# A change to a kernel

A Trainium2 kernel in Tile. Each change is traced through the code before it is run; then its result is given, and at the end why.

## The inputs

From the reference program:

~~~python
D_MODEL = 1024
BATCH = 1
SEQ = 512
DEPTH = 2
N_A_LAYERS = DEPTH // 2
N_B_LAYERS = DEPTH - N_A_LAYERS
GDN_HEADS = 8
GDN_DK = 128
GDN_DV = 128
GDN_QK_WIDTH = GDN_HEADS * GDN_DK
GDN_V_WIDTH = GDN_HEADS * GDN_DV
GDN_CONV = 4
GDN_CHUNK = 64
GDN_IN_WIDTH = 2 * GDN_QK_WIDTH + 2 * GDN_V_WIDTH + 2 * GDN_HEADS
FOX_HEADS = 16
FOX_HD = 64
FOX_WIDTH = FOX_HEADS * FOX_HD
FOX_QBLOCK = 128
KV_WIDTH = 2 * FOX_WIDTH + FOX_HEADS
D_FF = int(math.ceil(8 * D_MODEL / 3 / 256) * 256)
RMS_EPS = 1e-6
kernel_name = "yoco_gdn_fox_hybrid"
_drawn_inputs = setup_inputs
def setup_inputs(seed: int = 0) -> dict:
    key = jax.random.key(seed)
    ks = jax.random.split(key, 20)
    f32 = jnp.float32
    def w(k, shape, fan_in):
        return jax.random.normal(k, shape, f32) * (fan_in ** -0.5)
    def gain(k, shape):
        return 1.0 + 0.1 * jax.random.normal(k, shape, f32)
    x = jax.random.normal(ks[0], (BATCH, SEQ, D_MODEL), f32)
    a_init = jax.random.uniform(ks[9], (N_A_LAYERS, GDN_HEADS), f32, 1.0, 16.0)
    dt = jnp.exp(jax.random.uniform(ks[10], (N_A_LAYERS, GDN_HEADS), f32, math.log(1e-3), math.log(0.1)))
    return {
        "x": x,
        "pre_mix_norm": gain(ks[1], (DEPTH, D_MODEL)),
        "post_mix_norm": gain(ks[2], (DEPTH, D_MODEL)),
        "pre_ffn_norm": gain(ks[3], (DEPTH, D_MODEL)),
        "post_ffn_norm": gain(ks[4], (DEPTH, D_MODEL)),
        "w_ffn_in": w(ks[5], (DEPTH, D_MODEL, 2 * D_FF), D_MODEL),
        "w_ffn_out": w(ks[6], (DEPTH, D_FF, D_MODEL), D_FF),
        "gdn_w_in": w(ks[7], (N_A_LAYERS, D_MODEL, GDN_IN_WIDTH), D_MODEL),
        "gdn_conv": w(ks[8], (N_A_LAYERS, GDN_CONV, 2 * GDN_QK_WIDTH + GDN_V_WIDTH), GDN_CONV),
        "gdn_a_log": jnp.log(a_init),
        "gdn_dt_bias": dt + jnp.log(-jnp.expm1(-dt)),
        "gdn_out_norm": gain(ks[11], (N_A_LAYERS, GDN_DV)),
        "gdn_w_out": w(ks[12], (N_A_LAYERS, GDN_V_WIDTH, D_MODEL), GDN_V_WIDTH),
        "kv_norm": gain(ks[13], (D_MODEL,)),
        "w_kv": w(ks[14], (D_MODEL, KV_WIDTH), D_MODEL),
        "b_forget": 2.0 + 0.5 * jax.random.normal(ks[15], (FOX_HEADS,), f32),
        "fox_w_q": w(ks[16], (N_B_LAYERS, D_MODEL, FOX_WIDTH), D_MODEL),
        "fox_w_o": w(ks[17], (N_B_LAYERS, FOX_WIDTH, D_MODEL), FOX_WIDTH),
    }
def setup_inputs(seed=0):
    import zlib
    import numpy as np
    out = dict(_drawn_inputs(seed))
    spreads = {}
    factors = {}
    for name, (base, spread) in spreads.items():
        noise = np.random.default_rng([zlib.crc32(name.encode()), seed]).standard_normal(out[name].shape)
        drawn = base * np.exp(spread * noise) if base else spread * noise
        out[name] = __import__('jax').numpy.asarray(drawn.astype(out[name].dtype))
    for name, factor in factors.items():
        out[name] = (out[name] * factor).astype(out[name].dtype)
    return out
~~~

## The kernel

This version passes the check below. Parts that the changes do not touch are left out, as marked.

~~~python
from contextlib import ExitStack
import numpy as np
import concourse.bass as bass
import concourse.tile as tile
from concourse import mybir
from concourse._compat import with_exitstack
from concourse.tensor_handle import DRamTensorHandle, PSumTensorHandle, SBTensorHandle
F32 = mybir.dt.float32
F32R = mybir.dt.float32r
BF16 = mybir.dt.bfloat16
AF = mybir.ActivationFunctionType
ALU = mybir.AluOpType
AX = mybir.AxisListType
P = 128
T = 512
D = 1024
KT = D // P
NC = T // P
GH = 8
FH = 16
DFF = 2816
FT = DFF // P
EPS = 1e-6
NEG = -1e30
ORDERED = {mybir.EngineType.PE, mybir.EngineType.DVE, mybir.EngineType.Activation, mybir.EngineType.Pool,
           mybir.EngineType.SP}
SLACK = 0.1
NEVER = 1e9
class Tile:
    def __init__(self, tag, index, pool, shape, dt, name, kw):
        self.tag, self.index, self.name, self.tile = tag, index, name, None
        self.before, self.last, self.cells, self.uses, self.first = None, None, {}, [], None
        space = str(pool.space)
        handle = PSumTensorHandle if bass.MemoryType.PSUM in space else DRamTensorHandle if bass.MemoryType.DRAM in space else SBTensorHandle
        self.proto = handle(name, shape, dt).ap()
        self.make = lambda: pool.tile(shape, dt, name=name, **kw)
    def real(self):
        if self.tile is None:
            self.tile = self.make()
        return self.tile
class View:
    def __init__(self, tensor, steps, proto):
        self.tensor, self.steps, self.proto = tensor, steps, proto
    def __getattr__(self, name):
        if name in ("rearrange", "bitcast", "unsqueeze", "broadcast_to"):
            return lambda *a, **k: View(self.tensor, (*self.steps, (name, a, k)), getattr(self.proto, name)(*a, **k))
        return getattr(self.proto, name)
    def __getitem__(self, key):
        return View(self.tensor, (*self.steps, ("__getitem__", (key,), {})), self.proto[key])
    def real(self):
        v = self.tensor.real()
        for name, a, k in self.steps:
            v = getattr(v, name)(*a, **k)
        return v
    def cells(self):
        (row, n), *dims = self.proto.ap
        key = (self.proto.offset, self.proto.ap, self.proto.dtype)
        if key not in CELLS:
            b = 2 if self.proto.dtype == BF16 else 4
            at = np.zeros(1, int) + self.proto.offset % row
            for step, count in dims:
                at = (at[:, None] + step * np.arange(count)[None]).reshape(-1)
            cols = np.unique(at * b // 128)
            p0 = self.proto.offset // row
            CELLS[key] = [(q, int(c)) for q in range(p0 // 32, (p0 + n - 1) // 32 + 1) for c in cols]
        return CELLS[key]
CELLS = {}
class Item:
    def __init__(self, eng, call, op, args, kw, plan):
        self.eng, self.call, self.op, self.args, self.kw = eng, call, op, args, kw
        self.on = "SP" if op == "dma_start" else eng
        self.busy, self.late, self.shares, self.outs, self.ins, self.grid = plan.noted
        self.step = plan.step
    def issue(self):
        real = lambda v: v.real() if isinstance(v, View) else v
        self.call(*[real(v) for v in self.args], **{k: real(v) for k, v in self.kw.items()})
class Group:
    def __init__(self, index, item):
        self.index, self.on, self.items, self.busy = index, item.on, [item], item.busy
        self.late, self.shares, self.grid = item.late, item.shares, item.grid
        self.before, self.after = {}, {}
def change(old, new):
    if None in (old, new) or old == new:
        return 0.0
    return 0.09 if new[0] and not old[0] else 0.05 if old[1:] != new[1:] else 0.0
class Plan:
    def __init__(self):
        self.free = dict.fromkeys(("PE", "DVE", "ACT", "POOL", "SP"), 0.0)
        self.written, self.read = {}, {}
        self.base, self.tags, self.bufs, self.held = {}, {}, {}, set()
        self.shared, self.finish, self.grid = [], 0.0, None
        self.items, self.step = [], 0
    def now(self):
        return self.free["PE"]
    def idle_until(self, t):
        self.free["PE"] = max(self.free["PE"], t)
    def engine(self, eng, name):
        plan = self
        class Planned:
            def __getattr__(self, op):
                def emit(*args, **kw):
                    plan.note(name, op, args, kw)
                    plan.items.append(Item(name, getattr(eng, op), op, args, kw, plan))
                return emit
        return Planned()
    def tile(self, tag, bufs, pool, shape, dt, name):
        names = self.tags.setdefault(tag or name, [])
        self.bufs[tag or name] = bufs
        assert len(names) < bufs or names[-bufs].name not in self.held, (tag, names[-bufs].name)
        at = 0.0
# ... lines 111 to 121 left out
    def parts(ap):
        row, *dims = ap.ap
        lo = ap.offset % row[0] if row[0] else ap.offset
        hi = lo + sum(max(0, step) * (n - 1) for step, n in dims)
        return range(lo // P, hi // P + 1)
    def hold(self, t, on=True):
        (self.held.add if on else self.held.discard)(t.tensor.name)
    def drop(self, t):
        self.read[t.tensor.name] = {0: 0.0}
    def slot(self, tag):
        names = self.tags.get(tag, [])
        bufs = self.bufs.get(tag, 0)
        if len(names) < bufs or not bufs:
            return 0.0
        old = names[-bufs].name
        if not self.read.get(old) or old in self.held:
            return NEVER
        return max(v for d in (self.written, self.read) for v in d.get(old, {}).values())
    def ready(self, *aps):
        t = 0.0
        for ap in aps:
            name = ap.tensor.name
            d = self.written.get(name, {})
            t = max([t, self.base.get(name, 0.0)] + [d.get(i, 0.0) for i in self.parts(ap)])
        return t
# ... lines 147 to 150 left out
        psum = any(bass.MemoryType.PSUM in str(a.space) for a in ins)
# ... lines 152 to 244 left out
        same = g and it.on == "PE" == g.on and it.step == g.items[-1].step and it.grid == g.grid
# ... lines 246 to 252 left out
        def after(other, lat):
            if other is not g:
                follow[other] = max(follow.get(other, -1.0), lat)
# ... lines 256 to 314 left out
        at, e = best
# ... lines 316 to 341 left out
def ordered(items):
# ... lines 343 to 355 left out
    SCH=(groups,start)
    return sorted(groups, key=lambda g: (start[g], g.index)), start
ROUNDS = 4
STAY = 0.0
LOG = []
# ... lines 361 to 381 left out
):
    nc = tc.nc
    plan = Plan()
    PE, DVE, ACT, POOL, SP = (
# ... lines 386 to 388 left out
    def pool(name, bufs=1, **kw):
        return ctx.enter_context(tc.tile_pool(name=name, bufs=bufs, **kw))
# ... lines 391 to 395 left out
    kpool = pool("work")
    spool = pool("small")
    psum = pool("psum", space=bass.MemoryType.PSUM)
    dram = pool("dram", space=bass.MemoryType.DRAM)
    counter = [0]
    def nm(s):
        counter[0] += 1
        return f"{s}_{counter[0]}"
    def t2(tag, bufs, dt=F32, p=None):
        return plan.tile(tag, bufs, (p or kpool), [P, T], dt, nm(tag))
    def a_tile():
        return t2("a", 8, p=apool)
    def w_tile():
        return t2("w", 8)
    def h_pair(dt=F32R):
        return plan.tile("h", 8, hpool, [P, 2, T], dt, nm("h"))
    def b_pair(dt=F32R):
        return plan.tile("b", 23, bpool, [P, 2, T], dt, nm("b"))
    def small(shape, tag, bufs, dt=F32):
        return plan.tile(tag, bufs, spool, shape, dt, nm(tag))
    def bank(tag, bufs):
        return plan.tile(tag, bufs, psum, [P, T], F32, nm(tag))
    def prj():
        return bank("prj", 3)
    def mid():
        return bank("mid", 2)
    def sm():
        return bank("sm", 2)
    def obank():
        return bank("ob", 1)
    def f(ap):
        return ap.bitcast(F32)
    def ck(c, n=P):
        return slice(c * n, (c + 1) * n)
    cst_sb = plan.tile(None, 1, const, [P, 2, P], F32, "cst_sb")
# ... lines 431 to 433 left out
    gains_sb = plan.tile(None, 1, const, [P, gains.shape[1]], F32, "gains_sb")
    heads_sb = plan.tile(None, 1, const, [P, 32], F32, "heads_sb")
    conv_sb = plan.tile(None, 1, const, [P, 24, 4], F32, "conv_sb")
    def gain(i, kt):
        return gains_sb[:, i * KT + kt : i * KT + kt + 1]
    PRE_MIX, POST_MIX, PRE_FFN, POST_FFN, KVN = 0, 2, 4, 6, 8
    onorm = gains_sb[:, 9 * KT : 9 * KT + 1]
    identb = plan.tile(None, 1, const, [P, P], BF16, "identb")
    negb = plan.tile(None, 1, const, [P, P], BF16, "negb")
    negq = plan.tile(None, 1, const, [P, P], BF16, "negq")
    SLR = plan.tile(None, 1, const, [P, P], F32R, "SLR")
    ones = plan.tile(None, 1, const, [P, P], F32, "ones")
    mhalf = plan.tile(None, 1, const, [P, NC], F32, "mhalf")
    phalf = plan.tile(None, 1, const, [P, NC], F32, "phalf")
    junk0 = plan.tile(None, 1, const, [P, 1], F32, "junk0")
# ... lines 449 to 451 left out
    def signal(name, after=0.0):
        signals[name] = max(plan.now(), current[0][5], plan.finish)
    def spawn(gen, prio=0.0):
        tasks.append([prio, len(tasks), plan.now(), gen, (), 0.0])
# ... lines 456 to 470 left out
        live = tasks
# ... lines 472 to 501 left out
    def land(pieces=1):
        i = len(landed)
        src, n, _, cols, _, _ = seq[i]
        t = plan.tile("wf", 4, wpool, [P, KT, P], F32, nm("wf"))
        landed.append(t)
        step = n // pieces
        return [lambda k=k: SP.dma_start(out=t[:, k : k + step, :cols], in_=src[:, k : k + step])
                for k in range(0, n, step)]
    def halve(pieces=1, act=ACT, dve=None):
# ... lines 511 to 515 left out
        else:
            hi = plan.tile("wh", 4, wpool, [P, KT, P], F32R, nm("wh"))
# ... lines 518 to 520 left out
        elif not thin:
            lo = plan.tile("wl", 4, wpool, [P, KT, P], F32R, nm("wl"))
# ... lines 523 to 530 left out
        def piece(k):
            a, h, l = (w[:, k : k + step, :cols] for w in (t, hi, lo))
            act.activation(h, a, AF.Copy)
            (dve or eng).tensor_tensor(out=l, in0=a, in1=f(h), op=ALU.subtract)
# ... lines 535 to 537 left out
    def landing():
        while len(landed) < min(used[0] + 5 + AHEAD, len(ready) + 4, len(seq)):
            for go in land():
                go()
    def next_halves():
        i = len(ready)
        landing()
        late = plan.free["DVE"] - plan.now()
        slow = late > 4.0 and used[0] < i and "n0.rs0" in signals
        for go in halve(dve=POOL if slow else DVE):
            go()
        landing()
        signal(f"half{i}")
    def halver():
        while len(ready) < len(seq):
            i = len(ready)
            if seq[i][5]:
                yield ("#b",)
            elif len(ring) > 3:
                yield (f"left{ring[-4]}",)
            yield (lambda: 0.0 if used[0] >= i else min(plan.free["DVE"], plan.free["POOL"]) - 0.4,)
            if len(ready) == i:
                next_halves()
    def calm(x=0.3):
        return lambda: plan.free["DVE"] - x
    def unit():
        i = used[0]
        used[0] += 1
        while len(ready) <= i:
            next_halves()
        landing()
        return ready[i]
    def spent(hi, n):
        i = index[hi.tensor.name]
        left[i] -= n
        if not left[i]:
            signals[f"left{i}"] = plan.now()
    MM = 0.216
    def product(ps, w, k, xp, first, last, tok=slice(0, T)):
        hi, lo = w
        PE.matmul(ps, lhsT=hi[:, k], rhs=xp[:, 0, tok], start=first, stop=False)
        PE.matmul(ps, lhsT=lo[:, k], rhs=xp[:, 0, tok], start=False, stop=False)
        PE.matmul(ps, lhsT=hi[:, k], rhs=xp[:, 1, tok], start=False, stop=last)
        spent(hi, tok.stop - tok.start)
    def thin_product(ps, w, k, xp):
        for i in range(2):
            PE.matmul(ps[0:32], lhsT=w[:, k], rhs=xp[:, i], start=k == 0 and i == 0, stop=k == KT - 1 and i == 1)
        spent(w, T)
    def products(ps, w, h, n=KT, first=True, last=True, tok=slice(0, T)):
        for k in range(n):
            yield (max(plan.base[ps.tensor.name], plan.ready(w[0][:, k], w[1][:, k], h[k][:, 0, tok], h[k][:, 1, tok])),)
            product(ps, w, k, h[k], first and k == 0, last and k == n - 1, tok)
    def split(pair, src):
        ACT.activation(pair[:, 0], src, AF.Copy)
        DVE.tensor_tensor(out=pair[:, 1], in0=src, in1=f(pair[:, 0]), op=ALU.subtract)
    HALF = (slice(0, T // 2), slice(T // 2, T))
    def accumulate(acc, src, k, tok, act=ACT, dve=DVE):
        sq = w_tile() if k else acc
        act.activation(sq[:, tok], src, AF.Square)
        if k:
            dve.tensor_tensor(out=acc[:, tok], in0=acc[:, tok], in1=sq[:, tok], op=ALU.add)
    def token_sums(ps, src, chunks):
        for c in chunks:
            PE.matmul(ps[:, c : c + 1], lhsT=src[:, ck(c)], rhs=ones[:, 0:1], start=True, stop=True)
    def token_rsqrt(acc, tok, r, use):
# ... lines 603 to 606 left out
        token_sums(ps, acc, cs)
        m = small([P, NC], "tokr", 4)
        DVE.tensor_scalar(out=m[:, sl], in0=ps[:, sl], scalar1=1.0 / D, scalar2=EPS, op0=ALU.mult, op1=ALU.add)
        POOL.tensor_tensor(out=r[:, sl], in0=m[:, sl], in1=mhalf[:, sl], op=ALU.pow)
# ... lines 611 to 615 left out
    def halves_of(x, k, sets, hs, tok, act=ACT, dve=DVE):
        for (g, _), h in zip(sets, hs):
            hi, lo, src = h[k][:, 0, tok], h[k][:, 1, tok], x[k][:, tok]
            act.activation(hi, src, AF.Copy, scale=gain(g, k))
            dve.scalar_tensor_tensor(out=lo, in0=src, scalar=gain(g, k), in1=f(hi), op0=ALU.mult, op1=ALU.subtract)
    class Norm:
        def __init__(self, name, sets):
            self.name, self.sets = name, sets
            self.h = [[alloc() for _ in range(KT)] for _, alloc in sets]
            self.acc, self.rs, self.r = w_tile(), w_tile(), small([P, NC], "tokn", 2)
        def factor(self, i, tok):
            def use(ps):
                ACT.activation(self.rs[:, tok], ps, AF.Copy)
            yield from token_rsqrt(self.acc, tok, self.r, use)
            signal(f"{self.name}.rs{i}")
    def boundary(i, x, mix, acc, g, norm):
        tok = HALF[i]
        r = small([P, NC], "tokp", 2)
        banks = []
        yield from token_rsqrt(acc, tok, r, banks.append)
# ... lines 636 to 649 left out
    def statistics(i, x, norm):
        tok = HALF[i]
        yield (calm(),)
        for k in range(KT):
            accumulate(norm.acc, x[k][:, tok], k, tok)
            yield (calm(),)
        yield from norm.factor(i, tok)
        if len(norm.sets) > 1:
            for k in range(KT):
                yield (calm(),)
                halves_of(x, k, norm.sets[1:], norm.h[1:], tok)
            signal(f"{norm.name}.g{i}")
    def mix_tiles():
        pairs = [b_pair(F32) for _ in range(KT // 2)]
        return [pairs[o // 2][:, o % 2] for o in range(KT)]
    def parts(n):
        return [range(k, min(k + KT, n)) for k in range(0, n, KT)]
# ... lines 667 to 671 left out
        def evac(o, ps, tok):
            if added:
                DVE.tensor_tensor(out=mix[o][:, tok], in0=ps[:, tok], in1=mix[o][:, tok], op=ALU.add)
                accumulate(acc, mix[o][:, tok], o, tok)
            else:
                accumulate(acc, ps[:, tok], o, tok)
                ACT.activation(mix[o][:, tok], ps[:, tok], AF.Copy)
# ... lines 679 to 711 left out
    TAIL = 3
    AHEAD = 3
    def add(w, eng, n=KT, cols=P, thin=False, ahead=False):
        seq.append((w, n, eng, cols, thin, ahead))
    def out_units(w, k0, nk, eng, tail=True):
        def one(o, e=None):
            for r in parts(nk):
                add(w[o][:, k0 + r[0] : k0 + r[-1] + 1], e or eng(), len(r))
        for o in range(KT - TAIL if tail else KT):
            one(o)
        if tail:
            for o in range(KT - TAIL, KT):
                one(o, DVE)
# ... lines 725 to 740 left out
    def set_aside(pss):
        raw = [b_pair(F32) for _ in range((len(pss) + 1) // 2)]
        raw = [raw[i // 2][:, i % 2] for i in range(len(pss))]
        for t, ps in zip(raw, pss):
            ACT.activation(t, ps, AF.Copy)
        return raw
# ... lines 747 to 760 left out
    def token_logits(ps, norm, dst, n=2):
        rows = w_tile()
        m = n * 16
        DVE.tensor_tensor(out=rows[0:m], in0=ps[0:m], in1=norm.rs[0:m], op=ALU.mult)
        yield ("done", "#sm")
        ps = sm()
        for c in range(NC):
            PE.transpose(ps[:, ck(c, m)], rows[0:m, ck(c)], ident[0:m, 0:m])
        part = ps[:, 0 : NC * m].rearrange("p (c i h) -> p c i h", i=n, h=16)
        DVE.tensor_copy(dst, part[:, :, 0])
        if n == 2:
            DVE.tensor_tensor(out=dst, in0=part[:, :, 1], in1=dst, op=ALU.add)
    def sc(name, dt=F32):
        return plan.tile(None, 1, const, [P, NC, GH], dt, name)
    beta, g, eG, eGn, egl, w_t, u_t, q_t = (sc(n) for n in ("beta", "g", "eG", "eGn", "egl", "w_t", "u_t", "q_t"))
    ghl = plan.tile(None, 1, const, [P, 2, NC, GH], F32R, "ghl")
    EG, KA, og = [], [], [None] * GH
    diag = []
    def blocks():
        return b_pair(F32).rearrange("p a (b c) -> p (a b) c", c=32)
    def gates(ps, n0):
        yield ("n0.rs0",)
        ba = small([P, NC, 16], "ba", 1)
        yield from token_logits(ps, n0, ba, 1)
        ealog = small([P, GH], "ealog", 1)
        ACT.activation(ealog, heads_sb[:, 0:8], AF.Exp)
        ta = small([P, NC, GH], "sp", 5)
        DVE.tensor_tensor(
            out=ta, in0=ba[:, :, 8:16], in1=heads_sb[:, 8:16].unsqueeze(1).broadcast_to([P, NC, GH]), op=ALU.add
        )
        softplus_parts(g, ta, lambda: small([P, NC, GH], "sp", 5), ACT, DVE)
        DVE.scalar_tensor_tensor(
            out=g, in0=g, scalar=-1.0, in1=ealog.unsqueeze(1).broadcast_to([P, NC, GH]), op0=ALU.mult, op1=ALU.mult
# ... lines 794 to 802 left out
        ps = sm()
        PE.matmul(ps[:, 0:32], lhsT=U, rhs=gflat, start=True, stop=True)
        PE.matmul(ps[:, 32:64], lhsT=ones, rhs=gflat, start=True, stop=True)
        ACT.activation(eG.rearrange("p c h -> p (c h)"), ps[:, 0:32], AF.Exp)
        DVE.tensor_scalar(out=eGn, in0=eG, scalar1=-1.0, scalar2=None, op0=ALU.mult)
        ACT.activation(egl.rearrange("p c h -> p (c h)"), ps[:, 32:64], AF.Exp)
        Ub = U.unsqueeze(1).unsqueeze(1).broadcast_to([P, 2, NC, P])
        def steps(hd):
            u2 = b_pair()
            DVE.tensor_tensor(
                out=u2.rearrange("p i (c t) -> p i c t", t=P), in0=Ub,
                in1=f(ghl)[:, :, :, hd : hd + 1].broadcast_to([P, 2, NC, P]), op=ALU.mult,
            )
            return u2
        u2 = [steps(0), steps(1)]
        for hd in range(GH):
            if hd % 2 == 0:
                EG.append(b_pair(F32))
            yield ("#mid", plan.ready(u2[hd]))
            ps = mid()
            PE.matmul(ps, lhsT=SLR, rhs=u2[hd][:, 0], start=True, stop=False)
            PE.matmul(ps, lhsT=SLR, rhs=u2[hd][:, 1], start=False, stop=False)
            PE.matmul(ps, lhsT=identb, rhs=negb.unsqueeze(1).broadcast_to([P, NC, P]), start=False, stop=True)
            ACT.activation(EG[hd // 2][:, hd % 2], ps, AF.Exp)
            if hd + 2 < GH:
                u2.append(steps(hd + 2))
        signal("E")
    def conv_taps(ps, rs, i, dst):
        raw = ps
        if rs is not None:
            yield ("#a",)
            raw = a_tile()
            DVE.tensor_tensor(out=raw, in0=ps, in1=rs, op=ALU.mult)
            plan.hold(ps, False)
        ACT.activation(dst, raw, AF.Copy, scale=conv_sb[:, i, 3:4])
        for s in (1, 2, 3):
            yield (calm(),)
            DVE.scalar_tensor_tensor(
                out=dst[:, s:], in0=raw[:, : T - s], scalar=conv_sb[:, i, 3 - s : 4 - s], in1=dst[:, s:],
                op0=ALU.mult, op1=ALU.add,
            )
        plan.hold(ps, False)
    def k_post(hd, ps, rs):
        kT = KA[hd // 2][0][:, hd % 2]
        AT = KA[hd // 2][1][:, hd % 2]
        yield ("n0.rs0",) if rs is not None else (calm(),)
        yield from conv_taps(ps, rs, 8 + hd, kT)
        yield ("E",)
        ACT.activation(kT, kT, AF.Silu)
        yield ("#a",)
        sq = a_tile()
        ACT.activation(sq, kT, AF.Square)
        yield (plan.ready(sq), "#sm")
        ps2 = sm()
        token_sums(ps2, sq, range(NC))
        se = small([P, NC], "se", 2)
        DVE.tensor_scalar(out=se, in0=ps2[:, 0:NC], scalar1=EPS, scalar2=None, op0=ALU.add)
        POOL.tensor_tensor(out=u_t[:, :, hd], in0=se, in1=phalf, op=ALU.pow)
        DVE.reciprocal(out=w_t[:, :, hd], in_=se)
        DVE.tensor_tensor(out=w_t[:, :, hd], in0=w_t[:, :, hd], in1=beta[:, :, hd], op=ALU.mult)
        yield ("#mid",)
        ps = mid()
        for c in range(NC):
            PE.matmul(ps[:, ck(c)], lhsT=kT[:, ck(c)], rhs=kT[:, ck(c)], start=True, stop=True)
        DVE.tensor_tensor(out=AT, in0=ps, in1=EG[hd // 2][:, hd % 2], op=ALU.mult)
        for c in range(NC):
            ACT.activation(AT[:, ck(c)], AT[:, ck(c)], AF.Copy, scale=w_t[:, c, hd : hd + 1])
        for b in range(4):
            rows = slice(b * 32, b * 32 + 32)
            src = AT[rows].rearrange("p (c t) -> p c t", t=P)[:, :, b * 32 : b * 32 + 32]
            dst = diag[0][rows, hd * 4 : hd * 4 + 4]
            if b % 2:
                DVE.tensor_copy(dst, src)
            else:
                ACT.activation(dst, src, AF.Copy)
        signal(f"A{hd}")
    def inverse():
        yield tuple(f"A{hd}" for hd in range(GH))
        A_l = blocks()
        DVE.transpose(A_l.rearrange("p s c -> p c s"), diag[0].rearrange("p g c -> p c g"))
        Tl = blocks()
        DVE.memset(Tl, 0.0)
        DVE.memset(Tl.rearrange("p a b -> p (a b)")[:, 0 : 32 * 32 : 33], 1.0)
        yield ("done",)
        for s in range(31):
            n, m = 31 - s, s + 1
            pr = small([P, 256], "pr", 1)[:, : n * m].rearrange("p (n m) -> p n m", m=m)
            DVE.tensor_tensor(
                out=pr, in0=A_l[:, s, s + 1 :].unsqueeze(2).broadcast_to([P, n, m]),
                in1=Tl[:, s : s + 1, 0:m].broadcast_to([P, n, m]), op=ALU.mult,
            )
            DVE.tensor_tensor(out=Tl[:, s + 1 :, 0:m], in0=Tl[:, s + 1 :, 0:m], in1=pr, op=ALU.subtract)
            yield ("done",)
        TTd = blocks()
        DVE.transpose(TTd.rearrange("p g c -> p c g"), Tl)
        Td = blocks()
        DVE.transpose(Td.rearrange("p g s -> p s g"), Tl.rearrange("p c s -> p s c"))
        yield ("done",)
        for q in range(4):
            into_place(q, TTd)
            spawn(merge(q, Td), -2.5)
            yield (calm(),)
    def into_place(q, TTd):
        AT2 = KA[q][1].rearrange("p h (c t) -> p (h c) t", t=P)
        for b in range(4):
            rows = slice(b * 32, b * 32 + 32)
            DVE.tensor_copy(AT2[rows, :, b * 32 : b * 32 + 32], TTd[rows, q * 8 : q * 8 + 8])
    def merge(q, Td):
        if q:
            yield (f"o{2 * q - 2}",)
        tn = a_tile().rearrange("p (c s) -> p c s", s=64)
        POOL.memset(tn[0:32, :, 32:64], 0.0)
        AT2 = KA[q][1].rearrange("p h (c t) -> p (h c) t", t=P)
        gs = slice(q * 8, q * 8 + 8)
        for b in range(3):
            rows = slice(b * 32, b * 32 + 32)
            o = 32 if b == 1 else 0
            ACT.activation(tn[rows, :, o : o + 32], Td[rows, gs], AF.Copy)
        yield ("done", "#mid")
        X = w_tile().rearrange("p (g s) -> p g s", s=64)
        ps = mid().rearrange("p (g s) -> p g s", s=64)
        for g8 in range(8):
            for p0 in (0, 64):
                PE.matmul(ps[p0 + 32 : p0 + 64, g8, 0:32], lhsT=AT2[p0 : p0 + 32, g8, p0 + 32 : p0 + 64],
                          rhs=tn[p0 : p0 + 32, g8, 0:32], start=True, stop=True)
        for p0 in (0, 64):
            DVE.tensor_copy(X[p0 + 32 : p0 + 64, :, 0:32], ps[p0 + 32 : p0 + 64, :, 0:32])
        yield ("done", "#mid")
        ps = mid().rearrange("p (g s) -> p g s", s=64)
        for g8 in range(8):
            for p0 in (0, 64):
                PE.matmul(ps[p0 : p0 + 32, g8, 0:32], lhsT=X[p0 + 32 : p0 + 64, g8, 0:32],
                          rhs=AT2[p0 + 32 : p0 + 64, g8, p0 + 32 : p0 + 64], start=True, stop=True)
            PE.matmul(ps[32:64, g8, 0:32], lhsT=AT2[32:64, g8, 32:64], rhs=X[32:64, g8, 0:32], start=True, stop=True)
        for p0 in (0, 64):
            ACT.activation(AT2[p0 : p0 + 32, :, p0 + 32 : p0 + 64], ps[p0 : p0 + 32, :, 0:32], AF.Copy, scale=-1.0)
        ACT.activation(tn[32:64, :, 0:32], ps[32:64, :, 0:32], AF.Copy, scale=-1.0)
        yield ("done", "#mid")
        ps = mid().rearrange("p (g s) -> p g s", s=64)
        for g8 in range(8):
            PE.matmul(ps[64:128, g8], lhsT=AT2[0:64, g8, 64:128], rhs=tn[0:64, g8], start=True, stop=True)
        X = w_tile().rearrange("p (g s) -> p g s", s=64)
        DVE.tensor_copy(X[64:128], ps[64:128])
        yield ("done", "#mid")
        ps = mid().rearrange("p (g s) -> p g s", s=64)
        for g8 in range(8):
            PE.matmul(ps[0:64, g8], lhsT=X[64:128, g8], rhs=AT2[64:128, g8, 64:128], start=True, stop=True)
        ACT.activation(AT2[0:64, :, 64:128], ps[0:64], AF.Copy, scale=-1.0)
        signal(f"T{q}")
    Q, V, Z = {}, {}, []
    def q_post(hd, ps, rs):
        kT, E = KA[hd // 2][0][:, hd % 2], EG[hd // 2][:, hd % 2]
        pq = b_pair(F32)
        qT, PT = pq[:, 0], pq[:, 1]
        Q[hd] = (qT, PT)
        yield (calm(),)
        yield from conv_taps(ps, rs, hd, qT)
        ACT.activation(qT, qT, AF.Silu)
        yield ("#a",)
        sq = a_tile()
        ACT.activation(sq, qT, AF.Square)
        yield (plan.ready(qT), "#mid")
        ps = mid()
        for c in range(NC):
            PE.matmul(ps[:, ck(c)], lhsT=kT[:, ck(c)], rhs=qT[:, ck(c)], start=True, stop=True)
        DVE.tensor_tensor(out=PT, in0=ps, in1=E, op=ALU.mult)
        yield (plan.ready(sq), "#sm")
        ps = sm()
        token_sums(ps, sq, range(NC))
        DVE.tensor_scalar(
            out=q_t[:, :, hd], in0=ps[:, 0:NC], scalar1=EPS * P, scalar2=EPS * EPS * P, op0=ALU.mult, op1=ALU.add
        )
        signal(f"q{hd}")
    def v_post(hd, ps, rs):
        yield (calm(), "#a")
        vT = a_tile()
        yield from conv_taps(ps, rs, 16 + hd, vT)
        ACT.activation(vT, vT, AF.Silu)
        yield ("done", "#mid")
        ps = mid()
        for c in range(NC):
            PE.transpose(ps[:, ck(c)], vT[:, ck(c)], ident)
        vu = w_tile()
        for c in range(NC):
            ACT.activation(vu[:, ck(c)], ps[:, ck(c)], AF.Copy, scale=u_t[:, c, hd : hd + 1])
        V[hd] = vu
        signal(f"v{hd}", 2.0)
    def z_post(hd, ps, rs):
        if hd % 2 == 0:
            Z.append(b_pair(F32))
        zs = Z[hd // 2][:, hd % 2]
        if rs is not None:
            DVE.tensor_tensor(out=zs, in0=ps, in1=rs, op=ALU.mult)
            plan.hold(ps, False)
        yield ("E",)
        ACT.activation(zs, ps if rs is None else zs, AF.Silu)
        plan.hold(ps, False)
        signal(f"z{hd}", 2.0)
    def recurrence(hd):
        kT, AT, E = KA[hd // 2][0][:, hd % 2], KA[hd // 2][1][:, hd % 2], EG[hd // 2][:, hd % 2]
        yield (f"T{hd // 2}", f"q{hd}", f"v{hd}") + ((f"s{hd - 1}",) if hd else ()) + ("#mid",)
        qT, PT = Q[hd]
        vu = V[hd]
        ps = mid()
        for c in range(NC - 1):
            PE.transpose(ps[:, ck(c)], kT[:, ck(c)], ident)
        kd = w_tile()
        for c in range(NC - 1):
            DVE.tensor_scalar(
                out=kd[:, ck(c)], in0=ps[:, ck(c)], scalar1=E[:, c * P + P - 1 : c * P + P], scalar2=None, op0=ALU.mult
            )
        ms = small([P, NC], "ms", 2)
        junk = small([P, P], "junk", 1)
        o = w_tile()
        S = None
        for c in range(NC):
            rhs = vu[:, ck(c)]
            if S is not None:
                yield (plan.ready(S), "#sm", "#ob")
                ps = sm()
                PE.matmul(ps[:, :P], lhsT=kT[:, ck(c)], rhs=S, start=True, stop=True)
                rhs = small([P, P], "rhs", 2)
                DVE.scalar_tensor_tensor(
                    out=rhs, in0=ps[:, :P], scalar=eGn[:, c, hd : hd + 1], in1=vu[:, ck(c)], op0=ALU.mult, op1=ALU.add
                )
                ps = obank()
                PE.matmul(ps[:, :P], lhsT=qT[:, ck(c)], rhs=S, start=True, stop=True)
                ACT.activation(o[:, ck(c)], ps[:, :P], AF.Copy, scale=eG[:, c, hd : hd + 1])
            yield (plan.ready(rhs), "#sm")
            ps = sm()
            PE.matmul(ps[:, :P], lhsT=AT[:, ck(c)], rhs=rhs, start=True, stop=True)
            y = small([P, P], "y", 2)
            ACT.activation(y, ps[:, :P], AF.Copy, scale=w_t[:, c, hd : hd + 1])
            yield (plan.ready(y), "#sm", "#ob")
            if c < NC - 1:
                ps = sm()
                PE.matmul(ps[:, :P], lhsT=kd[:, ck(c)], rhs=y, start=True, stop=True)
                S2 = small([P, P], "S", 3)
                if S is None:
                    DVE.tensor_copy(S2, ps[:, :P])
                else:
                    DVE.scalar_tensor_tensor(
                        out=S2, in0=S, scalar=egl[:, c, hd : hd + 1], in1=ps[:, :P], op0=ALU.mult, op1=ALU.add
                    )
            ps = obank()
            PE.matmul(ps[:, :P], lhsT=PT[:, ck(c)], rhs=y, start=True, stop=True)
            if S is None:
                DVE.tensor_copy(o[:, ck(c)], ps[:, :P])
            else:
                DVE.tensor_tensor(out=o[:, ck(c)], in0=ps[:, :P], in1=o[:, ck(c)], op=ALU.add)
            ACT.activation(junk, o[:, ck(c)], AF.Square, accum_out=ms[:, c : c + 1])
            S = S2
        signal(f"s{hd}")
        DVE.scalar_tensor_tensor(
            out=ms, in0=ms, scalar=1.0 / P, in1=q_t[:, :, hd], op0=ALU.mult, op1=ALU.add
        )
        fo = small([P, NC], "fo", 2)
        POOL.tensor_tensor(out=fo, in0=ms, in1=mhalf, op=ALU.pow)
        for c in range(NC):
            DVE.tensor_scalar(out=o[:, ck(c)], in0=o[:, ck(c)], scalar1=fo[:, c : c + 1], scalar2=None, op0=ALU.mult)
        signal(f"o{hd}", 0.0)
        yield (f"z{hd}", "done", "#mid")
        ps = mid()
        for c in range(NC):
            PE.transpose(ps[:, ck(c)], o[:, ck(c)], ident)
        t = a_tile()
        DVE.scalar_tensor_tensor(out=t, in0=ps, scalar=onorm, in1=Z[hd // 2][:, hd % 2], op0=ALU.mult, op1=ALU.mult)
        og[hd] = b_pair()
        yield (calm(),)
        split(og[hd], t)
        signal(f"og{hd}", 2.0)
    F1 = FT - KT
    def ffn_main(x, layer, norm, norm_of=None):
        h = norm.h[0]
        acts = []
        held = {}
        mix = None
        def done(j, ps):
            if j % 2 == 0:
                s = w_tile()
                DVE.tensor_tensor(out=s, in0=ps, in1=norm.rs, op=ALU.mult)
                ACT.activation(s, s, AF.Silu)
                held[0] = s
            else:
                u = w_tile()
                DVE.tensor_tensor(out=u, in0=ps, in1=norm.rs, op=ALU.mult)
                DVE.tensor_tensor(out=u, in0=u, in1=held[0], op=ALU.mult)
                a = b_pair()
                split(a, u)
                acts.append(a)
        raw = yield from first_units(norm)
        wait = f"{norm.name}.rs1"
        todo = list(enumerate(raw))
        for j in range(len(raw), 2 * (F1 if norm_of else FT)):
            yield ("#prj",)
            ps = prj()
            yield from products(ps, unit(), h)
            if j < len(raw) + 2 and signals.get(wait, 1e9) > plan.now():
                todo.append((j, *set_aside([ps])))
                continue
            todo.append((j, ps))
            yield (wait,)
            for e in todo:
                done(*e)
            todo = []
        if not norm_of:
            return (yield from last_products(acts, x))
        mix = mix_tiles()
        for o in range(KT):
            yield ("#prj",)
            ps = prj()
            for r in parts(F1):
                yield from products(ps, unit(), [acts[k] for k in r], len(r), r[0] == 0, r[-1] == F1 - 1)
            ACT.activation(mix[o], ps, AF.Copy)
        del acts[:]
        for j in range(2 * F1, 2 * FT):
            yield ("#prj",)
            ps = prj()
            yield from products(ps, unit(), h)
            done(j, ps)
        return (yield from out_products(acts, POST_FFN + layer, (), lambda: x, norm_of, mix))
    def turned(x, xt):
        for c in range(NC):
            for i in range(2):
                yield (calm(), "#mid")
                ps = mid()
                for k in range(KT // 2):
                    PE.transpose(ps[:, ck(k)], x[i * KT // 2 + k][:, ck(c)], ident)
                ACT.activation(xt[c][:, i], ps, AF.Copy)
    def last_products(ops, x):
        xt = [h_pair(F32) for _ in range(NC)]
        row = h_pair(F32)
        SP.dma_start(out=row, in_=gain_row)
        mix = [h_pair(F32) for _ in range(NC // 2)]
        mean = small([P, NC], "mean", 1)
        spawn(turned(x, xt), -1)
        def sums(c, ps):
            t = small([P, 1], "ss", 4)
            ACT.activation(w_tile(), ps, AF.Square, accum_out=t)
            return t
        def first_half(c, ps):
            m = mix[c // 2][:, c % 2]
            t = sums(c, ps)
            DVE.tensor_tensor(out=m, in0=ps, in1=row[:, 0], op=ALU.mult)
            DVE.tensor_scalar(out=mean[:, c : c + 1], in0=t, scalar1=1.0 / D, scalar2=EPS, op0=ALU.mult, op1=ALU.add)
        def second_half(c, ps):
            m = w_tile()
            t = sums(c, ps)
            DVE.tensor_tensor(out=m, in0=ps, in1=row[:, 1], op=ALU.mult)
            r = small([P, 1], "rr", 4)
            DVE.scalar_tensor_tensor(out=r, in0=t, scalar=1.0 / D, in1=mean[:, c : c + 1], op0=ALU.mult, op1=ALU.add)
            POOL.tensor_tensor(out=r, in0=r, in1=mhalf[:, 0:1], op=ALU.pow)
            for i, a in enumerate((mix[c // 2][:, c % 2], m)):
                o = xt[c][:, i]
                DVE.scalar_tensor_tensor(out=o, in0=a, scalar=r, in1=o, op0=ALU.mult, op1=ALU.add)
                SP.dma_start(out=out[:, c, i * T : i * T + T], in_=o)
        for i, use in enumerate((first_half, second_half)):
            pss = []
            for c in range(NC):
                if i:
                    yield ("#mid" if c < 2 else "#sm",)
                    pss.append(mid() if c < 2 else sm())
                else:
                    yield ("#prj" if c < 3 else "#ob",)
                    pss.append(prj() if c < 3 else obank())
            for us in [[u] for u in range(FT // 2 - 3)] + [list(range(FT // 2 - 3, FT // 2))]:
                ws = [unit() for _ in us]
                for c in range(NC):
                    for u, w in zip(us, ws):
                        for j in range(2):
                            hi, lo = (v.rearrange("p (a b) c -> p a (b c)", a=2)[:, j] for v in w)
                            k = 2 * u + j
                            yield (plan.ready(hi, lo, ops[k][:, 0, ck(c)], ops[k][:, 1, ck(c)]),)
                            for n, (x2, m) in enumerate(((0, hi), (0, lo), (1, hi))):
                                PE.matmul(pss[c], lhsT=ops[k][:, x2, ck(c)], rhs=m,
                                          start=k == 0 and n == 0, stop=k == FT - 1 and n == 2)
                            spent(w[0], T)
                    if us[-1] == FT // 2 - 1:
                        use(c, pss[c])
    spf = plan.tile(None, 1, const, [P, NC, FH], F32, "spf")
    oT = [None] * (FH // 2)
    K, Qf, Vf = {}, {}, {}
    crow = [None]
    def forget(ps, norm):
        fl = small([P, NC, FH], "fl", 2)
        yield from token_logits(ps, norm, fl)
        DVE.scalar_tensor_tensor(
            out=fl, in0=fl, scalar=-1.0, in1=heads_sb[:, 16:32].unsqueeze(1).broadcast_to([P, NC, FH]),
            op0=ALU.mult, op1=ALU.subtract,
        )
        softplus_parts(spf, fl, lambda: small([P, NC, FH], "sp2", 4))
        yield ("done", "#sm")
        ps = sm()
        PE.matmul(ps[:, : NC * FH], lhsT=U, rhs=spf.rearrange("p c h -> p (c h)"), start=True, stop=False)
        for c in range(NC - 1):
            PE.matmul(ps[:, (c + 1) * FH : NC * FH], lhsT=ones, rhs=spf[:, c : c + 1].broadcast_to([P, NC - 1 - c, FH]),
                      start=False, stop=c == NC - 2)
        ncum = small([P, NC, FH], "fl", 2)
        DVE.tensor_copy(ncum.rearrange("p c h -> p (c h)"), ps[:, : NC * FH])
        yield ("done", "#mid")
        ps = mid()
        for c in range(NC):
            PE.transpose(ps[0:FH, ck(c)], ncum[:, c], ident)
        rows = b_pair()
        split(rows[0:FH], ps[0:FH])
        crow[0] = plan.tile(None, 1, dram, [FH, 2, T], F32, "crow")
        SP.dma_start(out=crow[0], in_=f(rows[0:FH]))
        signal("crow")
    HEAD = (slice(0, 64), slice(64, 128))
    def operand_tiles():
        for par in range(2):
            pairs = [h_pair(), h_pair()]
            ones_q, gates_k = (list(t[:, j] for j in range(2)) for t in pairs)
            for j in range(2):
                POOL.memset(f(ones_q[j]), 0.0)
                POOL.memset(f(gates_k[j]), 0.0)
                o = 64 * (1 - j)
                POOL.memset(f(ones_q[j][o : o + 2]), 1.0)
            QZ.append(ones_q)
            KL.append(gates_k)
    QZ, KL = [], []
    def fk_post(pr, ps, rs):
        kf = w_tile()
        DVE.tensor_tensor(out=kf, in0=ps, in1=rs, op=ALU.mult)
        yield ("crow",) + ((f"as{pr - 2}",) if pr > 1 else ())
        kk = b_pair()
        kl = KL[pr % 2]
        for j in range(2):
            o = 64 * (1 - j)
            SP.dma_start(out=f(kl[j][o : o + 2]), in_=crow[0][2 * pr + j])
            ACT.activation(kk[HEAD[j], j], kf[HEAD[j]], AF.Copy)
            ACT.activation(kk[HEAD[1 - j], j], kf[HEAD[j]], AF.Copy)
            DVE.tensor_tensor(out=kl[j][HEAD[j]], in0=kf[HEAD[j]], in1=f(kk[HEAD[j], j]), op=ALU.subtract)
        K[pr] = kk
        signal(f"fk{pr}", 4.0)
    def fq_post(pr, ps, rs):
        qf = w_tile()
        DVE.scalar_tensor_tensor(out=qf, in0=ps, scalar=0.125, in1=rs, op0=ALU.mult, op1=ALU.mult)
        qq = b_pair()
        for j in range(2):
            ACT.activation(qq[HEAD[j], j], qf[HEAD[j]], AF.Copy)
            DVE.tensor_tensor(out=qq[HEAD[1 - j], j], in0=qf[HEAD[j]], in1=f(qq[HEAD[j], j]), op=ALU.subtract)
        Qf[pr] = qq
        signal(f"fq{pr}", 3.5)
# ... lines 1247 to 1267 left out
    def attention(pr):
# ... lines 1269 to 1274 left out
        for i in reversed(range(NC)):
            n = (i + 1) * P
            pp = b_pair(F32)
            m = small([P, 8], "m", 4)
            pss = []
            for j in range(2):
# ... lines 1281 to 1323 left out
    def eng():
        phase[0] += 1
        return POOL if phase[0] % 3 == 0 else DVE
    def eng_mix():
        phase[0] += 1
        return DVE if phase[0] % 3 == 0 else POOL
    GDN_ORDER = [("k", i) for i in range(5)] + [("z", 0), ("k", 5), ("z", 1), ("k", 6), ("z", 2), ("k", 7)]
    GDN_ORDER += [("z", i) for i in range(3, GH)]
    for hd in range(GH):
        GDN_ORDER += [("q", hd), ("v", hd)]
    for kind, hd in GDN_ORDER:
# ... lines 1335 to 1338 left out
    def ffn_units(layer):
        if layer:
            for j in range(2 * FT):
                add(w_ffn_in[layer, j], DVE, ahead=j < AHEAD)
            for u in range(FT):
                add(w_down[u], DVE)
            return
        for i in range(2):
            for j in range(2 * F1 * i, 2 * (FT if i else F1)):
                add(w_ffn_in[layer, j], DVE if j < 4 else eng(), ahead=j < AHEAD)
            out_units(w_ffn_out[layer], F1 * i, FT - F1 if i else F1, eng, i == 1)
# ... lines 1350 to 1399 left out
        def first_factor():
            yield from n0.factor(0, full)
# ... lines 1402 to 1416 left out
        def operand():
            return (hs, None) if signals.get("n0.s", NEVER) <= plan.now() + 1.0 else (n0.h[0], n0.rs)
# ... lines 1419 to 1423 left out
        for kind, hd in GDN_ORDER:
# ... lines 1425 to 1446 left out
        def reload():
            for k in range(KT):
                t = a_tile()
                ACT.dma_start(out=t, in_=xT[:, k])
                x.append(t)
        yield tuple(f"og{i}" for i in range(GH - 1))
        def get_x():
            if not x:
                reload()
            return x
# ... lines 1457 to 1469 left out
        def queries():
            yield ("n2.rs1", "n2.g0", "n2.g1")
            for pr, t in enumerate(qs):
                fq_post(pr, t, n2.rs)
                yield (calm(),)
# ... lines 1475 to 1501 left out
def layout(x, pre_mix_norm, post_mix_norm, pre_ffn_norm, post_ffn_norm, w_ffn_in, w_ffn_out, gdn_w_in, gdn_conv,
           gdn_a_log, gdn_dt_bias, gdn_out_norm, gdn_w_out, kv_norm, w_kv, b_forget, fox_w_q, fox_w_o):
    c = np.ascontiguousarray
    def cols(w):
        k, m = w.shape
        return c(w.reshape(k // P, P, m // P, P).transpose(2, 1, 0, 3))
    def parts(v):
        return v.reshape(-1, P).T
    def rep(v):
        return np.broadcast_to(v[None], (P, v.shape[0]))
# ... lines 1512 to 1514 left out
    cst = np.stack([s == t, s <= t, s > t, np.where(s > t, NEG, 0.0), np.where(s < t, NEG, 0.0)]).astype(np.float32).transpose(1, 0, 2)
    small = np.stack([gdn_w_in[0][:, 4 * D :], w_kv[:, 2 * D :]])
    ffn_in = []
    for w in w_ffn_in:
        b = cols(w)
        ffn_in.append(np.stack([b[:FT], b[FT:]], 1).reshape(2 * FT, P, KT, P))
    return {
# ... lines 1522 to 1525 left out
        "heads": c(np.concatenate([rep(gdn_a_log[0]), rep(gdn_dt_bias[0]), rep(b_forget)], 1)),
        "w_small": c(small.reshape(2, KT, P, 16).transpose(0, 2, 1, 3)),
        "w_gdn": cols(gdn_w_in[0][:, : 4 * D]),
        "w_gdn_out": cols(gdn_w_out[0]),
# ... lines 1530 to 1538 left out
def program(arrays):
    import concourse.bacc as bacc
    nc = bacc.Bacc("TRN2", target_bir_lowering=False, num_devices=1, dynamic_dma_scratch_size=2048)
    args = [
        nc.dram_tensor(f"in_{n}_dram", a.shape, mybir.dt.from_np(a.dtype), kind="ExternalInput").ap()
        for n, a in arrays.items()
    ]
    args.append(nc.dram_tensor("out_0_dram", (P, NC, D), F32, kind="ExternalOutput").ap())
    with tile.TileContext(nc) as tc:
        trunk(tc, *args)
    return nc
def kernel(**inputs):
    from concourse.bass_utils import run_bass_kernel_spmd
    arrays = layout(**{n: np.asarray(a) for n, a in inputs.items()})
    nc = program(arrays)
    r = run_bass_kernel_spmd(nc, [{f"in_{n}_dram": a for n, a in arrays.items()}], core_ids=[0])
    got = r.results[0]["out_0_dram"]
    return np.ascontiguousarray(got.transpose(1, 0, 2).reshape(1, T, D))
~~~

## The check

Each version is built for the chip and then run in the instruction-level simulator with its race detector on. The run must end, and the outputs must be finite and agree with the reference within bounds. A version can fail by a data race, a semaphore race, a deadlock, NaN or inf, wrong values, a read of memory that it has not written, or a refusal by the build. The simulator fills memory that was never written with NaN and refuses most reads of bytes that still belong to an earlier tile. Tile gives a tile its slot at its first write; tiles of one tag take their slots in the order in which the code first writes them, while other ready work may be reordered; a deadlock over slots is found when the kernel is built.

## Change 1, to the kernel above

~~~diff
--- before.py
+++ after.py
@@ -1000,7 +1000,7 @@
         signal(f"z{hd}", 2.0)
     def recurrence(hd):
         kT, AT, E = KA[hd // 2][0][:, hd % 2], KA[hd // 2][1][:, hd % 2], EG[hd // 2][:, hd % 2]
-        yield (f"T{hd // 2}", f"q{hd}", f"v{hd}") + ((f"s{hd - 1}",) if hd else ()) + ("#mid",)
+        yield (f"T{hd // 2}", f"q{hd}", f"v{hd}") + ((f"s{hd - 2}",) if hd > 1 else ()) + ("#mid",)
         qT, PT = Q[hd]
         vu = V[hd]
         ps = mid()
@@ -1011,7 +1011,7 @@
             DVE.tensor_scalar(
                 out=kd[:, ck(c)], in0=ps[:, ck(c)], scalar1=E[:, c * P + P - 1 : c * P + P], scalar2=None, op0=ALU.mult
             )
-        ms = small([P, NC], "ms", 2)
+        ms = small([P, NC], "ms", 3)
         junk = small([P, P], "junk", 1)
         o = w_tile()
         S = None
@@ -1021,7 +1021,7 @@
                 yield (plan.ready(S), "#sm", "#ob")
                 ps = sm()
                 PE.matmul(ps[:, :P], lhsT=kT[:, ck(c)], rhs=S, start=True, stop=True)
-                rhs = small([P, P], "rhs", 2)
+                rhs = small([P, P], "rhs", 3)
                 DVE.scalar_tensor_tensor(
                     out=rhs, in0=ps[:, :P], scalar=eGn[:, c, hd : hd + 1], in1=vu[:, ck(c)], op0=ALU.mult, op1=ALU.add
                 )
@@ -1031,13 +1031,13 @@
             yield (plan.ready(rhs), "#sm")
             ps = sm()
             PE.matmul(ps[:, :P], lhsT=AT[:, ck(c)], rhs=rhs, start=True, stop=True)
-            y = small([P, P], "y", 2)
+            y = small([P, P], "y", 3)
             ACT.activation(y, ps[:, :P], AF.Copy, scale=w_t[:, c, hd : hd + 1])
             yield (plan.ready(y), "#sm", "#ob")
             if c < NC - 1:
                 ps = sm()
                 PE.matmul(ps[:, :P], lhsT=kd[:, ck(c)], rhs=y, start=True, stop=True)
-                S2 = small([P, P], "S", 3)
+                S2 = small([P, P], "S", 5)
                 if S is None:
                     DVE.tensor_copy(S2, ps[:, :P])
                 else:
~~~

### Trace

1. The hunks, in order.
- Hunk 1: the entry wait of `recurrence(hd)` changes from `s{hd-1}` to `s{hd-2}`, for `hd > 1`. Heads 0 and 1 have no `s` wait.
- Hunk 2: tag `ms` 2 to 3, [P, 4] F32, 32 bytes per slot. `junk` in the next line stays at 1 and `o = w_tile()` is unchanged.
- Hunk 3: tag `rhs` 2 to 3, 512 bytes per slot.
- Hunk 4: tag `y` 2 to 3, and tag `S` 3 to 5, 512 bytes per slot.

2. Hunk 1, which heads can overlap? `signal(f"s{hd}")` stands after the chunk loop. Before, head 1 entered its loop only after head 0's loop had been emitted. Now head 0 waits for T0, q0, v0 and head 1 for T0, q1, v1. Head 2 waits for s0, head 3 for s1, head 7 for s5. Two chains, even and odd, can be inside the loop together. Each loop yields up to three times per chunk, so emission can alternate between them.

3. Are the bytes read on entry ready? `T{hd // 2}`, `q{hd}` and `v{hd}` remain, so AT, `Q[hd]` and `V[hd]` are written first. The loop carries `S` only inside one generator; head 1 reads nothing of head 0's state. The dropped wait protected shared slots, not values.

4. `S`, five slots. A head writes S at c = 0, 1, 2, and c = 3 reads the last. With A0 written and B running ahead, A0, B0, B1, B2 are four tiles and A1 takes the fifth. In alternation A0, B0, A1, B1, A2, the sixth, B2, takes A0's slot; A0's last read is the update that wrote A1. This closes for two balanced chains.

5. `rhs` and `y`, three slots. `rhs` is written, then read by one matmul after one yield; `y` is read by the kd and PT matmuls without a yield between them. Two heads hold one live tile each, and a third slot remains. `ms` lives through a head to `fo`, with no yield after `signal(f"s{hd}")`; two live heads fit three slots.

6. PSUM: does `ob`, one bank, or `sm`, two, stay held across a yield? After `obank()` the matmul and its evacuation are emitted without a yield. The `sm` results are evacuated likewise. Neither tile stays open while the other generator is emitting.

7. `junk`, one slot. Each head makes its own tile, and each chunk runs `ACT.activation(junk, o[:, ck(c)], AF.Square, accum_out=ms[:, c : c + 1])`. First trip: A at c = 0 writes junk_A and takes the slot. If B reaches c = 0 before A's c = 3, junk_B's first write needs junk_A released, which needs A's Square at c = 3. Middle trip: the ACT order is A0, B0, A1, B1. B0 waits for A3, while A1 to A3 stand behind B0. The Trainium skill's PSUM page calls ScalarE's queue strict FIFO, so an ACT stream fixed in that order would wait for ever.

8. Does anything let A3 pass B0? B's later matmuls do not need B0, so A's chain could still advance if A's ACT work were placed ahead of B0. Ready work may be reordered before the engine streams are fixed, but the kernel imposes its own order through `ordered(items)`, and `ORDERED` names Activation. The treatment of `before`, `last` and `uses` is in omitted lines, as is the use of `ORDERED`; whether the order repairs this is not shown. Old code needed no repair, because all four junk_A writes were emitted before B's first.

9. `w`, eight slots: kd, o and vu per head, so two heads hold six and a third vu makes seven. `rows`, `X` and norm tiles also rotate there. This is tighter, but emission order is not shown in full.

10. Space: growth is 32 + 512 + 512 + 1024 = 2080 bytes. The printed tags come to roughly 217 KiB against 222 KiB (224 less the 2 KiB scratch asked for), leaving about 3 KiB after growth. No printed figure exceeds the limit. Operand kinds do not change.

11. Weighing: `S`, `rhs`, `y` and `ms` were widened for two heads, while `junk` was left at one slot and is written through the whole loop by both. The cyclic slot wait of step 7 is the first fault expected, found when the kernel is built, provided the heads alternate and the order on ACT is kept. The remaining doubt is the omitted ordering code, which might place A's writes first. The forecast is a deadlock.

Verdict before the run: it deadlocks (chance of passing: 35 in 100).

### Result

The version deadlocked.

~~~text
DeadlockException: Deadlock detected!
Tile wf_395_1847 (needed by I-1848, InstDMACopy from kernel.py::76) is waiting for a slot of tag 'wf' of pool 'weights' (bufs=4); all of that tag's slots are held by wf_252_1480, wf_267_1543, wf_277_1684, wf_370_1717.
Tile junk_309_1793 (needed by I-1795, InstActivation from kernel.py::76) is waiting for a slot of tag 'junk' of pool 'small' (bufs=1); all of that tag's slots are held by junk_302_1760.
Tile ob_336_1823 (needed by I-1824, InstMatmult from kernel.py::76) is waiting for a slot of tag 'ob' of pool 'psum' (bufs=1); all of that tag's slots are held by ob_331_1809.
If the tiles on a line above must be live at the same time, raise bufs= for their tag or give some of them another tag.
  line 1553, in kernel: nc = program(arrays)
  line 1547, in program: with tile.TileContext(nc) as tc:
~~~

## Trying a fix

Step 7 found it: `junk_309_1793` is the later head's tile, and `junk_302_1760`, the earlier head's, still holds the only slot. The `ob` and `wf` lines are likely consequences. The repair makes `junk` per chunk, so no slot is held between Squares.

~~~diff
--- before.py
+++ after.py
@@ -1013,5 +1013,4 @@
             )
         ms = small([P, NC], "ms", 3)
-        junk = small([P, P], "junk", 1)
         o = w_tile()
         S = None
@@ -1051,4 +1050,5 @@
             else:
                 DVE.tensor_tensor(out=o[:, ck(c)], in0=ps[:, :P], in1=o[:, ck(c)], op=ALU.add)
+            junk = small([P, P], "junk", 1)
             ACT.activation(junk, o[:, ck(c)], AF.Square, accum_out=ms[:, c : c + 1])
             S = S2
~~~

Each `junk` tile now has one write and no reader, so its slot is released by that Square and alternating heads cannot wait in a cycle; no bytes are added. The risk is a shortage that this one hid: eight `w` slots for two heads' `kd`, `o` and `vu` plus the merge's `X`, or five `S` slots if one head runs far ahead. Neither tag appears in the message, so passing is the likelier outcome. Chance of passing: 70 in 100.

The patched version passed the check.

The run confirms that with one `junk` tile per chunk the build no longer deadlocks and the outputs pass; the patched version was not run on a chip. The patch cures the fault and gives up neither the overlap of heads nor a widened tag. The forecast's doubts about `w` and `S` did not come true in this run. No run tested the widened tags one by one, so the need for each is not proven.

## Why change 1 failed

Deciding rule: a slot is held until its tile's last access, so a tile made once per head and written in every chunk holds its slot from the first chunk's Square to the last chunk's, though nothing reads it. This is Tile's release rule. Before change 1 the wait for `s{hd - 1}` protected the single slot, because that signal follows the loop and so all four Squares of the head before.

On a chip. The build stops while the instructions are being ordered, so no program exists and nothing reaches a chip.

The trace in hindsight. The forecast was right, for the right cause. Step 7 decided it.

Step 8 rested on left-out lines, the body of `ordered` and the use of `ORDERED`; the result settles that the order did not repair the cycle. Step 9 admitted that emission order was not fully shown. The patched version keeps the widened `S`, `rhs`, `y` and `ms` tags, eight `w` slots and the dropped wait, so the doubts on space and `w` slots did not stop that build.

To carry over. When a change lets two instances of a generator overlap, list every tag that the instance writes across its yields, scratch outputs included, and check that each has a slot for every tile that the overlapping instances hold at once, or that its tile is made and finished between two yields.
